# A change to a kernel

A Trainium2 kernel in raw Bass. Each change is traced through the code before it is run; then its result is given, and at the end why.

## The inputs

From the reference program:

~~~python
D_MODEL = 1024
BATCH = 1
SEQ = 512
DEPTH = 2
GRID_W = 64
CTX_LEN = 256
HEAD_DIM = 64
ROPE_THETA = 10000.0
EPS = 1e-6
Q_BLOCK = 128
A_Q_HEADS = 8
A_KV_HEADS = 2
A_WIDTH = A_Q_HEADS * HEAD_DIM
A_KV_WIDTH = A_KV_HEADS * HEAD_DIM
B_WIDTH = D_MODEL // 2
B_WINDOWS = (2, 4, 8, 16)
B_GROUPS = len(B_WINDOWS)
B_GROUP_W = B_WIDTH // B_GROUPS
EVEN_IN = A_WIDTH + 2 * A_KV_WIDTH + B_WIDTH
EVEN_MIX = A_WIDTH + B_WIDTH
C_Q_HEADS = 16
C_KV_HEADS = 4
C_WIDTH = C_Q_HEADS * HEAD_DIM
C_KV_WIDTH = C_KV_HEADS * HEAD_DIM
ODD_IN = C_WIDTH + 2 * C_KV_WIDTH
WINDOW = 128
N_SIDE = WINDOW // Q_BLOCK
BAND_BLOCKS = 2 * N_SIDE + 1
BAND_LEN = BAND_BLOCKS * Q_BLOCK
FFN_HIDDEN = int(math.ceil(8 * D_MODEL / 3 / 256)) * 256
N_EVEN = (DEPTH + 1) // 2
N_ODD = DEPTH // 2
DEPTH_2 = 1
CHUNK = 64
LEFT_CHUNKS = 8
BAND = (LEFT_CHUNKS + 1) * CHUNK
ATT_HEADS = 8
ATT_HEAD_DIM = 64
ATT_WIDTH = ATT_HEADS * ATT_HEAD_DIM
MAX_REL = 128
LRU_WIDTH = D_MODEL
LRU_BLOCKS = 16
N_SUB = 3
def setup_inputs(seed=0):
    out = dict(first_inputs(seed))
    for name, value in second_inputs(seed + 1).items():
        if name != "x":
            out[name + "_2"] = value
    return out
def setup_inputs(seed=0):
    import zlib
    import numpy as np
    out = dict(_drawn_inputs(seed))
    spreads = {}
    factors = {'g_pre_mix': 2.855,
     'g_post_ffn': 2.748,
     'we_q_gain': 8.0,
     'we_k_gain': 8.0,
     'wo_sink': 64.0,
     'norm_pre_2': 2.729,
     'norm_post_2': 3.616,
     'rel_bias_2': 3.744,
     'conv_b_2': 4.348,
     'lru_ba_2': 38.666,
     'lru_bx_2': 26.462}
    for name, (base, spread) in spreads.items():
        noise = np.random.default_rng([zlib.crc32(name.encode()), seed]).standard_normal(out[name].shape)
        drawn = base * np.exp(spread * noise) if base else spread * noise
        out[name] = __import__('jax').numpy.asarray(drawn.astype(out[name].dtype))
    for name, factor in factors.items():
        out[name] = (out[name] * factor).astype(out[name].dtype)
    return out
~~~

## The kernel

This version passes the check below. Parts that the changes do not touch are left out, as marked.

~~~python
from contextlib import ExitStack
import numpy as np
import concourse.bass as bass
from concourse import mybir
F32 = mybir.dt.float32
F32R = mybir.dt.float32r
ACT = mybir.ActivationFunctionType
ALU = mybir.AluOpType
AX = mybir.AxisListType
P = 128
D = 1024
KC = D // P
S, C = 512, 256
T = S + C
NQ = S // P
HD = 64
# ... lines 17 to 19 left out
NG = NH // 2
FFN_BLOCKS = 3 * NH
SCALE = HD ** -0.5
# ... lines 23 to 25 left out
RING = 4
BLK = 8 * P
POOL_W = (2, 4, 8, 16)
PAD = 16
UCOLS = PAD + S + 2 * PAD + C + PAD
# ... lines 31 to 35 left out
FIRST = {}
NBLK = 0
for _name, _count in STAGES:
    FIRST[_name] = NBLK
    NBLK += _count
MOD0, MOD1, MOD2, NMOD = 0, 48, 96, 168
MOD_FIRST, MOD_IN, MOD_OUT, MOD_TAIL, MOD_LATE, MOD_LAST = 16, 22, 42, 88, 98, 138
# ... lines 43 to 48 stand in the diff
          "l1_ffn_pre", "l1_ffn_post", "s0_pre", "s0_post", "s1_pre", "s1_post", "s2_pre", "s2_post"]
PASS_SEGS = {p: 2 if p[:2] == "l0" or p == "l1_mix_pre" else 1 for p in PASSES}
CONSTS = [("ident", [P]), ("blkones", [P]), ("cos", [S]), ("sin", [S]),
# ... lines 52 to 58 stand in the diff
def padded(cols):
    return (int(np.prod(cols)) + 7) // 8 * 8
# ... lines 61 to 63 left out
def before(name, kind=""):
    return sum(p.endswith(kind) for p in PASSES[:PASSES.index(name)])
# ... lines 66 to 68 left out
def write_program(nc, A, ctx):
    sems = {}
    def sem(name):
        if name not in sems:
            sems[name] = ctx.enter_context(nc.semaphore(name))
        return sems[name]
    X = 16512
# ... lines 76 to 79 left out
    WHL = H + 2 * KC * T * 4
    RAW = WHL + 2 * RING * BLK * 4
    MODRAW = RAW + RING * BLK * 4
    SCR = MODRAW + RING * BLK * 4
    CONST = SCR + 15360
    cursor = [CONST]
    def at(name, cols, off, dt=F32):
        return nc.alloc_sbuf_tensor_at(name, [P] + cols, dt, offset=off)
    def const(name, cols, dt=F32):
        t = at(name, cols, cursor[0], dt)
        cursor[0] += 4 * padded(cols)
        return t
# ... lines 92 to 99 left out
    modraw = at("modraw", [RING, BLK], MODRAW)
    c_rows, c2_row = modraw[:, 2:4, :], modraw[:, 3, :]
# ... lines 102 to 108 left out
    def part(name, cols):
        view = loaded[:, place[name]:place[name] + int(np.prod(cols))]
        if len(cols) == 1:
            return view
# ... lines 113 to 119 stand in the diff
    modv_a = [const("modv_l", [72]), const("modv_c", [72])]
    modv_b = [loaded[:, place[n]:place[n] + MOD1] for n in ("bmod", "edges")]
    c_cols = const("c_cols", [KC, 2])
    rms_t = const("rms_t", [T // 32])
    mod_acc = const("mod_acc", [8])
    vec_a = const("vec_a", [3, KC, 2])
# ... lines 126 to 132 stand in the diff
    dump = at("dump", [BLK], SCR + 11264)
    sq, rstd = at("sq", [2, S], SCR), at("rstd", [T], SCR + 4096)
# ... lines 135 to 143 stand in the diff
        for n, cols in (("q", [nq, tq]), ("k", [nk, tk]), ("v", [nv, wv])):
            for part in ("hi", "lo"):
# ... lines 146 to 158 left out
    ps = ctx.enter_context(nc.psum_tensor("ps", [P, 8, 512], F32))
    flat = ps[:].rearrange("p b n -> p (b n)")
    raw_landed = [sem(f"raw_landed{i}") for i in range(RING)]
    hi_ready, lo_ready = sem("hi_ready"), sem("lo_ready")
    w_used = sem("w_used")
# ... lines 164 to 170 stand in the diff
    mod_copied = sem("mod_copied")
    n_pair = sem("n_pair")
# ... lines 173 to 181 left out
    def load_block(sp, c, d=0):
        if c >= RING:
            sp.wait_ge(lo_ready, c - RING + 1 + d)
# ... lines 185 to 193 left out
    def split_lo(pool, c, d=0):
        if c >= NBLK:
            return
        pool.wait_ge(hi_ready, c + 1 + d)
        nc.gpsimd.tensor_tensor(w_lo[:, c % RING, :], raw[:, c % RING, :], w_hi[:, c % RING, :].bitcast(F32),
                                ALU.subtract).then_inc(lo_ready, 1)
# ... lines 200 to 220 left out
    def project_first(pe, x_hi, x_lo, c, outs, h_base, shared=()):
        pe.wait_ge(lo_ready, c + 2)
        for k in range(KC):
            pe.wait_ge(h_ready, h_base + k + 1)
            for b in range(2):
                mm = product(tiles(c + b)[k], (x_hi[:, k, :], x_lo[:, k, :]), outs[b], k == 0, k == 7)
                if k == KC - 1 and (b == 0 or not shared):
                    mm.then_inc(w_used, 1)
        if shared:
            project(x_hi, x_lo, c + 1, shared).then_inc(w_used, 1)
    def mods_of(c):
        tail = 2 * (KC + MOD_TAIL - MOD_FIRST)
        return (tail - 2 * (MOD_TAIL - c), 2) if c < MOD_TAIL else (tail + c - MOD_TAIL, 1)
    def load_mod(sp, c, i=0, n=0):
        ops, each = mods_of(c)
        slot, turn = (c - MOD_FIRST) % MOD_RING, (c - MOD_FIRST) // MOD_RING
        if turn > 0:
            sp.wait_ge(mod_ops, ops - (MOD_RING - 1) * each + i * (each * n))
        sp.dma_start(modraw[:, slot, :], A["mod_stream"][bass.ds(c - MOD_FIRST + i * n, 1)].rearrange("o p n -> (o p) n")
                     ).then_inc(mod_landed[slot], 16)
    def mod_block(dve, c, outs, where, i=0, n=0):
        ops, each = mods_of(c)
        slot, turn = (c - MOD_FIRST) % MOD_RING, (c - MOD_FIRST) // MOD_RING
        dve.wait_ge(mod_landed[slot], 16 * (turn + 1) + i * (n // MOD_RING * 16))
        for m in range(each):
# ... lines 246 to 251 stand in the diff
        for k in range(KC):
            first_there(pe, k)
            for j in range(KC):
                mm = nc.tensor.matmul(ps[:, 3, 2 * k:2 * k + 2], mod_pairs[k][:, 0, j * P:(j + 1) * P], c_cols[:, j, :],
                                      start=j == 0, stop=j == KC - 1)
        mm.then_inc(first_mods, 1)
    def first_scales(dve, chunks):
        for k in chunks:
            first_there(dve, k)
            for m in range(2):
                if k + m > 0:
                    dve.wait_ge(mod_ops, 2 * k + m)
                nc.vector.tensor_tensor_reduce(flat[:, 6 * 512:8 * 512], mod_pairs[k][:, 1, :], c_rows[:, m, :], 1.0, 0.0,
                                               ALU.mult, ALU.add, modv_a[0][:, 2 * k + m:2 * k + m + 1]
                                               ).then_inc(mod_ops, 1)
    def first_vectors(dve):
# ... lines 268 to 271 left out
        dve.wait_ge(mod_ops, 2 * KC)
# ... lines 273 to 278 left out
        ops, each = mods_of(c)
        first = MOD1 if c < MOD2 else MOD2
# ... lines 281 to 288 left out
        ops, each = mods_of(c1 - 1)
# ... lines 290 to 294 left out
    def vectors(dve, src, sub, slot, shift, scale, gate, res=1.0, nseg=2):
# ... lines 296 to 309 left out
        return sum(PAIRS[p] for p in PASSES[:PASSES.index(name)])
# ... lines 311 to 317 left out
        buf, last = square_buffer(name, k)
# ... lines 319 to 340 left out
    def norm_act(act, name, src, ready, blocks=()):
# ... lines 342 to 351 left out
        for (off, n), bank in zip(segs(2), banks):
# ... lines 353 to 369 left out
        for _ in range(WARM[PASS_SEGS[name]][after]):
# ... lines 371 to 390 left out
        bank = sum_bank(name, 0)
# ... lines 392 to 403 left out
    def pre_dve(dve, name, slot, dst_hi, dst_lo, make_vectors=None):
# ... lines 405 to 412 left out
        def low(j):
            dve.wait_ge(n_h, hb + j + 1)
            for si, (off, n) in enumerate(segs(PASS_SEGS[name])):
                ins = nc.vector.scalar_tensor_tensor(out=dst_lo[:, j, off:off + n], in0=scaled_chunk(j, si),
                                                     scalar=vec_b[:, slot, j, si:si + 1],
                                                     in1=dst_hi[:, j, off:off + n].bitcast(F32),
                                                     op0=ALU.add, op1=ALU.subtract)
            ins.then_inc(h_ready, 1)
            dve.wait_ge(h_ready, hb + j + 1)
# ... lines 422 to 437 left out
        added = len(DVE_ADDS) * before(name, "_post")
# ... lines 439 to 469 left out
        return dict(hi=at(tag + "hi", [2, n], HID, F32R), lo=at(tag + "lo", [2, n], HID + 8 * n, F32R),
                    silu=at(tag + "silu", [2, n], HID + 16 * n))
    FFN_BUFS = {1: ffn_buffers(1), 2: ffn_buffers(2)}
    def ffn(name, nseg, x, acc, post, mods=None):
        return dict(name=name, mods=mods, post=post, c0=FIRST[name], segs=segs(nseg), x=x, y=acc, h_base=8 * (before(post, "_pre") - 1), index=[
            "l0_ffn", "l1_ffn", "s_ffn1", "s_ffn2"].index(name), **FFN_BUFS[nseg])
# ... lines 476 to 499 left out
        first = [[(bank(0, si), off, n) for si, (off, n) in enumerate(f["segs"])] for bank in (gate_bank, up_bank)]
# ... lines 501 to 516 left out
                    mm = product(tiles(oa + b)[n], (f["hi"][:, b, :], f["lo"][:, b, :]),
                                 [(out_bank(f, n, si, last), off, w) for si, (off, w) in enumerate(f["segs"])], b == 0, b == 1)
# ... lines 519 to 583 left out
            ins = nc.vector.tensor_tensor(f["lo"][:, m % 2, off:off + n], up_bank(m % 2, si),
                                          f["hi"][:, m % 2, off:off + n].bitcast(F32), ALU.subtract)
# ... lines 586 to 627 left out
        def ready(eng, k):
            eng.wait_ge(sem(f["name"] + "_out_free"), CREDIT + KC * (NG - 1) + k + 1)
# ... lines 630 to 661 left out
        def ready(eng, k):
            eng.wait_ge(sem(name + "_y"), k + 1)
# ... lines 664 to 675 left out
        return dict(name=name, plan=in_plan(layer), c0=FIRST[name], norm=layer == 0,
                    **{s: sem(f"{name}_{s}") for s in ["out", "v_hi", "v_lo", "sh", "sin", "q", "hi", "lo"] + (
                        ["sq", "ss", "turn", "rms", "qn", "pads", "pool", "d_hi", "d_lo", "mix", "mix_hi", "mix_lo"]
                        if layer == 0 else [])})
# ... lines 680 to 691 left out
        plan, c0 = st["plan"], st["c0"]
# ... lines 693 to 737 left out
        plan, c0 = st["plan"], st["c0"]
# ... lines 739 to 807 left out
    def in_dve(dve, st, before_last=None):
        plan = st["plan"]
# ... lines 810 to 852 left out
    def pool_mean(dve, st, j, i):
        g = pool_group(j)
        dve.wait_ge(st["out"], i + 1)
        src, lo, hi = upad, 0, UCOLS
        for level in range(g + 1):
# ... lines 858 to 862 left out
            src = dst
        for first, n in ((PAD, S), (S + 3 * PAD, C)):
# ... lines 865 to 867 left out
        nc.vector.scalar_tensor_tensor(out=src[:, PAD:UCOLS - PAD], in0=src[:, PAD:UCOLS - PAD],
                                       scalar=1.0 / POOL_W[g], in1=upad[:, PAD:UCOLS - PAD], op0=ALU.mult,
                                       op1=ALU.subtract).then_inc(st["pool"], 1)
        dve.wait_ge(st["d_hi"], j + 1)
        nc.vector.tensor_tensor(d_lo[:, j % 2, 0:S], src[:, PAD:PAD + S], d_hi[:, j % 2, 0:S].bitcast(F32), ALU.subtract)
# ... lines 873 to 879 stand in the diff
                split_lo(pool, st["c0"] + i + RING)
            if kind == "qk":
                q, sh = qk_buf(st, j)
# ... lines 883 to 890 stand in the diff
                pool.wait_ge(st["lo"], j)
                for k, (a, b) in enumerate(((0, PAD), (PAD + S, S + 3 * PAD), (UCOLS - PAD, UCOLS))):
                    ins = nc.gpsimd.memset(upad[:, a:b], 0.0)
                ins.then_inc(st["pads"], 1)
    def pool_pe(pe, st):
        c = FIRST["l0_pool"]
        pe.wait_ge(lo_ready, c + 1)
        for n in range(4):
# ... lines 899 to 903 left out
            mm.then_inc(st["mix"] if n < 3 else w_used, 1)
    def pool_out_ready(eng, st, n):
        if n < 3:
            eng.wait_ge(st["mix"], n + 1)
        else:
            eng.wait_ge(w_used, FIRST["l0_pool"] + 1)
    def pool_act(act, st):
        for n in range(4):
            g = pool_group(n)
            pool_out_ready(act, st, n)
            for si, (off, w) in enumerate(segs(2)):
                ins = nc.scalar.activation(h_hi[:, 4 + g, off:off + w], pair(len(st["plan"]) + n, si, w), ACT.Copy,
                                           scale=pool_scale[:, g:g + 1])
            ins.then_inc(st["mix_hi"], 1)
        split_hi(act, FIRST["l0_pool"] + RING)
    def pool_dve(dve, st):
        for n in range(4):
            g = pool_group(n)
            dve.wait_ge(st["mix_hi"], n + 1)
            for si, (off, w) in enumerate(segs(2)):
                ins = nc.vector.scalar_tensor_tensor(out=h_lo[:, 4 + g, off:off + w],
                                                     in0=pair(len(st["plan"]) + n, si, w),
                                                     scalar=pool_scale[:, g:g + 1],
# ... lines 927 to 1157 stand in the diff
            for t in range(NQ):
                b0, b1 = max(t - 1, 0), min(t + 2, NQ)
                w = (b1 - b0) * P
                keys = [(0, S, C), (C, b0 * P, min(w, C))] + ([(2 * C, b0 * P + C, w - C)] if w > C else [])
# ... lines 1162 to 1164 left out
    def l1_extra(c, x):
        kc, t, b0, b1 = x[5]
        return [(C + (b - b0) * P, P) + ((ident_r[:, :], mask[:, :]) if b < t else (mask[:, :], ident_r[:, :]))
                for b in range(b0, b1) if b != t]
    l1_att = attention(
# ... lines 1170 to 1176 stand in the diff
        if t == 0:
            return [(0, P, ident[:, :], rel[:, head, P:2 * P])]
        return [((t - 1) * P, 2 * P, ident[:, :], rel[:, head, :])]
    s_att = attention(
# ... lines 1181 to 1187 stand in the diff
        "s_sig", "s_grs", "s_merged", "s_merged_hi", "s_merged_lo"))
    def bank_of(j, i):
        return flat[:, bass.ds(512 * j + i * (512 * RING), 512)]
    def s_in_pe(pe):
        c0 = FIRST["s_in"]
        project_first(pe, n_hi, n_lo, c0, [[(ps[:, i, :], 0, S)] for i in range(2)], 8 * before("s1_pre", "_pre"))
        for i in range(2, 8):
            pe.wait_ge(lo_ready, c0 + i + 1)
            if i >= 4:
                pe.wait_ge(s_lo, i - 3)
            project(n_hi, n_lo, c0 + i, [(ps[:, i % 4, :], 0, S)]).then_inc(w_used, 1)
        for i in range(4):
            c = c0 + 8 + i
            pe.wait_ge(lo_ready, c + 1)
# ... lines 1202 to 1207 left out
            mm.then_inc(w_used, 1)
# ... lines 1209 to 1342 left out
        def low(n):
            dve.wait_ge(rhi, n + 1)
            nc.vector.tensor_tensor(rec_l[:, n, :], rec[:, n % 2, :], rec_hi[:, n, :].bitcast(F32), ALU.subtract
                                    ).then_inc(rec_lo, 1)
            dve.wait_ge(rec_lo, n + 1)
# ... lines 1348 to 1403 left out
    def softplus_dve(dve):
# ... lines 1405 to 1408 left out
        nc.vector.tensor_scalar(sp_u[:], sp_e[:], 1.0, None, ALU.add).then_inc(sp_u_ready, 1)
# ... lines 1410 to 1423 left out
    def softplus_act(act):
        act.wait_ge(setup, 2)
        nc.scalar.activation(sp_e[:], sp_abs[:], ACT.Exp, scale=-1.0).then_inc(sp_exp, 1)
        act.wait_ge(sp_u_ready, 1)
        nc.scalar.activation(sp_l[:], sp_u[:], ACT.Ln).then_inc(sp_exp, 1)
    l0_in, l1_in = in_stage(0), in_stage(1)
    for st, name in ((l0_in, "l0_mix_pre"), (l1_in, "l1_mix_pre")):
# ... lines 1431 to 1440 stand in the diff
    s_ffn1 = ffn("s_ffn1", 1, (n_hi, n_lo), y1, "s0_post", ((), None, MOD_LAST, (2, 1), modv_a))
# ... lines 1442 to 1453 left out
    def _(sp):
# ... lines 1455 to 1466 left out
        sp.wait_ge(cact_ready, 2)
# ... lines 1468 to 1474 stand in the diff
        def ffn_stream(f):
            start, _, m0, each, _ = f["mods"]
# ... lines 1477 to 1483 left out
            def step(c, d, group, last):
                g, _, i = group
# ... lines 1486 to 1586 left out
        norm_act(act, "s2_post", stream_y1, ffn_y_ready(s_ffn2), ffn_last_blocks(s_ffn2))
# ... lines 1588 to 1594 stand in the diff
        def first_modulation(dve):
            first_scales(dve, range(SCALES_AHEAD, KC))
            first_vectors(dve)
# ... lines 1598 to 1608 stand in the diff
        out_dve(dve, "l0_out", y, "l0_mix_post", out_mods)
        mod_bias(dve, MOD_FIRST, MOD_OUT, modv_a, MOD0)
# ... lines 1611 to 1624 left out
        def masks(dve):
            dve.wait_ge(late_landed, 16)
            nc.vector.tensor_copy(mask[:], mask_raw[:])
            nc.vector.tensor_copy(ident_r[:], ident[:]).then_inc(sem("mask_ready"), 1)
# ... lines 1629 to 1648 left out
        vectors(dve, modv_a, 4, 0, 0, 1, 2, 0.5, nseg=1)
# ... lines 1650 to 1670 left out
    def _(pool):
        nc.gpsimd.memset(ones[:], 1.0)
        nc.gpsimd.memset(eps_col[:], EPS).then_inc(setup, 1)
        def stage(c0, c1):
            repeat(pool, c0 + RING, min(c1 + RING, NBLK), split_lo)
        def ffn_stage(f, pre_name, n):
            x_chunk(pool, before(pre_name, "_post"), DVE_ADDS[-1])
            x_chunk(pool, before(pre_name, "_post"), POOL_ADDS[-1])
            nc.gpsimd.memset(f["y"][:, :, 0:n], 0.0).then_inc(y_zero, 1)
# ... lines 1680 to 1704 stand in the diff
        post_pool(pool, "s2_post", y1)
    @block.tensor
    def _(pe):
        pe.wait_ge(setup, 1)
        pe.wait_ge(c_landed, 32)
        for i in range(2 * D // 512):
            mm = nc.tensor.matmul(ps[:, i, :], ones[0:1, :], c_line[:, i // 2, i % 2 * 512:(i % 2 + 1) * 512],
                                  start=True, stop=True)
        mm.then_inc(c_spread, 1)
# ... lines 1714 to 1719 left out
        def l0_free(pe):
            pe.wait_ge(l0_in["mix_lo"], 4)
# ... lines 1722 to 1777 left out
def kernel(**inputs):
# ... lines 1779 to 1781 left out
    def chunks(v):
        v = v.reshape(v.shape[:-1] + (v.shape[-1] // P, P))
        return np.moveaxis(v, -1, 0)
# ... lines 1785 to 1813 left out
    q0 = np.concatenate([heads(c, c + 4) for c in range(4)])
# ... lines 1815 to 1840 left out
    ident = np.eye(P, dtype=np.float32)
    blkones = (p[:, None] // HD == p[None, :] // HD).astype(np.float32)
# ... lines 1843 to 1846 left out
    cos = np.cos(ang).astype(np.float32)
    sin = (np.sin(ang) * np.where(p % 32 < 16, -1.0, 1.0)[:, None]).astype(np.float32)
    edges = np.ones((4, 2, 8), np.float32)
    for g, w in enumerate(POOL_W):
        for e in range(8):
            edges[g, 0, e] = w / (e + w - w // 2) if e < w // 2 else 1.0
            left = 7 - e
            edges[g, 1, e] = w / (w // 2 + min(left + 1, w - w // 2))
# ... lines 1855 to 1860 stand in the diff
    rb = a["rel_bias_2"][0]
    packed = dict(
# ... lines 1863 to 1869 stand in the diff
    off = 0
# ... lines 1871 to 1874 left out
    index = np.minimum(256 + p[:, None] - np.arange(2 * P)[None, :], 256)
    rel = np.ascontiguousarray(rb[:, index].transpose(1, 0, 2))
    def diagonal(w):
        out = np.zeros((P, KC, P), np.float32)
        out[0:HD, :, 0:HD] = w[0::2].transpose(1, 0, 2)
        out[HD:P, :, HD:P] = w[1::2].transpose(1, 0, 2)
        return out
# ... lines 1882 to 1896 left out
~~~

## The check

Each version is built for the chip and then run in the instruction-level simulator with its race detector on. The run must end, and the outputs must be finite and agree with the reference within bounds. A version can fail by a data race, a semaphore race, a deadlock, NaN or inf, wrong values, a read of memory that it has not written, or a refusal by the build. The simulator fills memory that was never written with NaN and refuses most reads of bytes that still belong to an earlier tile.

## Change 1, to the kernel above

~~~diff
--- before.py
+++ after.py
@@ -43,6 +43,7 @@
 SCALES_AHEAD = 2
 FIRST_SEMS = 4
 MOD_RING = 2
+HALVINGS = 10
 DVE_ADDS = (0, 2, 3, 5, 7)
 POOL_ADDS = tuple(k for k in range(KC) if k not in DVE_ADDS)
 PASSES = ["l0_mix_pre", "l0_mix_post", "l0_ffn_pre", "l0_ffn_post", "l1_mix_pre", "l1_mix_post",
@@ -52,7 +53,7 @@
           ("bmod", [NMOD]),
           ("gpre", [7, KC]), ("gpost", [7, KC]), ("qk_gain", [2]), ("pool_scale", [4]),
           ("edges", [4, 2, 8]),
-          ("nsink", [16]),
+          ("sinks", [16]),
           ("relc", [8]),
           ("conv_w", [KC, CONV]), ("conv_b", [KC]), ("lru_ba", [KC]), ("lru_bx", [KC]),
           ("lru_s8", [KC])]
@@ -113,7 +114,7 @@
         names = "abc"[:len(cols)]
         sizes = dict(zip(names, cols))
         return view.rearrange(f"p ({' '.join(names)}) -> p {' '.join(names)}", **sizes)
-    (ident, blkones, cos, sin, bmod, gpre, gpost, qk_gain, pool_scale, edges, nsink, relc, conv_w,
+    (ident, blkones, cos, sin, bmod, gpre, gpost, qk_gain, pool_scale, edges, sinks, relc, conv_w,
      conv_b, lru_ba, lru_bx, lru_s8) = (part(n, c) for n, c in CONSTS)
     ones = const("ones", [P])
     lru_n8 = const("lru_n8", [KC])
@@ -126,7 +127,7 @@
     vec_b = const("vec_b", [3, KC, 2])
     vec_g = const("vec_g", [3, KC, 2])
     eps_col, root_col = const("eps_col", [1]), const("root_col", [1])
-    smax, negm, rsum, esink, rinv = (const(n, [4]) for n in ("smax", "negm", "rsum", "esink", "rinv"))
+    negm, rsum, rinv = (const(n, [4]) for n in ("negm", "rsum", "rinv"))
     assert cursor[0] <= nc.sbuf_usable_end, (cursor[0], nc.sbuf_usable_end)
     nsq, tn = at("nsq", [2, T], SCR), at("tn", [2, T], SCR + 8 * T)
     n_rstd = at("n_rstd", [T], SCR + 16 * T)
@@ -135,9 +136,7 @@
     qn, qraw, tsh = at("qn", [T], SCR + 7168), at("qraw", [T], SCR + 10240), at("tsh", [S], SCR + 13312)
     upad, sA, sB = (at(n, [UCOLS], SCR + 4096 + i * UCOLS * 4) for i, n in enumerate(("upad", "sA", "sB")))
     prob = at("prob", [2, T], SCR)
-    qs_hi, qs_lo = at("qs_hi", [2, 2, P], RAW + 16 * T, F32R), at("qs_lo", [2, 2, P], RAW + 16 * T + 2048, F32R)
-    opair, dg = at("opair", [2, P], SCR + 10240), at("dg", [2, P], SCR + 11264)
-    dump_att = at("dump_att", [BLK], SCR + 6144)
+    opair, mod_prod = at("opair", [2, P], SCR + 10240), at("mod_prod", [BLK], SCR + 6144)
     pt_hi, pt_lo = at("pt_hi", [2, T], RAW, F32R), at("pt_lo", [2, T], RAW + 8 * T, F32R)
     def mixer_buffers(tag, off, nq, tq, nk, tk, nv, wv):
         out = []
@@ -164,7 +163,7 @@
     mod_landed = [sem(f"mod_landed{i}") for i in range(MOD_RING)]
     first_landed = [sem(f"mod_first_landed{k}") for k in range(FIRST_SEMS)]
     first_mods = sem("first_mods")
-    mod_ops = sem("mod_ops")
+    mod_ops, mod_halves = sem("mod_ops"), sem("mod_halves")
     x_landed, const_landed, late_landed = sem("x_landed"), sem("const_landed"), sem("late_landed")
     setup = sem("setup")
     c_landed, cact_ready = sem("c_landed"), sem("cact_ready")
@@ -246,6 +245,19 @@
             dve.wait_ge(mod_ops, ops + m + i * (each * n))
             nc.vector.tensor_tensor_reduce(where, modraw[:, slot, :], c_rows[:, m, :] if c < MOD2 else c2_row, 1.0, 0.0,
                                            ALU.mult, ALU.add, outs[m]).then_inc(mod_ops, 1)
+    def mod_block_pool(pool, c, outs):
+        ops, each = mods_of(c)
+        slot, turn = (c - MOD_FIRST) % MOD_RING, (c - MOD_FIRST) // MOD_RING
+        pool.wait_ge(mod_landed[slot], 16 * (turn + 1))
+        for m in range(each):
+            pool.wait_ge(mod_ops, ops + m)
+            nc.gpsimd.tensor_tensor(mod_prod[:], modraw[:, slot, :], c_rows[:, m, :], ALU.mult).then_inc(mod_halves, 1)
+            for j in range(HALVINGS):
+                pool.wait_ge(mod_halves, (ops + m - 2 * KC) * HALVINGS + j + 1)
+                n = BLK >> (j + 1)
+                last = j == HALVINGS - 1
+                nc.gpsimd.tensor_tensor(outs[m] if last else mod_prod[:, 0:n], mod_prod[:, 0:n], mod_prod[:, n:2 * n], ALU.add
+                                        ).then_inc(mod_ops if last else mod_halves, 1)
     def first_there(eng, k):
         eng.wait_ge(first_landed[k % FIRST_SEMS], 16 * (k // FIRST_SEMS + 1))
     def first_shifts(pe):
@@ -873,7 +885,7 @@
         nc.vector.tensor_tensor(d_lo[:, j % 2, S:T], src[:, S + 3 * PAD:S + 3 * PAD + C],
                                 d_hi[:, j % 2, S:T].bitcast(F32), ALU.subtract).then_inc(st["d_lo"], 1)
         dve.wait_ge(st["d_lo"], j + 1)
-    def in_pool(pool, st, before_last=None):
+    def in_pool(pool, st):
         j = 0
         for i, (kind, buf, n, gain, ns) in enumerate(st["plan"]):
             if st["norm"]:
@@ -883,8 +895,6 @@
                 pool.wait_ge(st["sh"], j + 1)
                 nc.gpsimd.tensor_tensor(sh[:, 0:S], sh[:, 0:S], sin[:, :], ALU.mult).then_inc(st["sin"], 1)
                 j += 1
-            if before_last and i == len(st["plan"]) - 1:
-                before_last(pool)
             if not st["norm"]:
                 split_lo(pool, st["c0"] + i + RING)
             if kind == "u" and n == 0:
@@ -927,231 +937,167 @@
                                                      in1=h_hi[:, 4 + g, off:off + w].bitcast(F32),
                                                      op0=ALU.mult, op1=ALU.subtract)
             ins.then_inc(st["mix_lo"], 1)
-    def attention(name, units, q, k, v, out, qchunk, kchunk, vcol, outchunk, next_block, extra=None, sink=None,
-                  unroll=False):
+    def attention(name, units, q, k, v, out, qchunk, kchunk, vcol, outchunk, next_block, ready, extra=None, sink=None):
+        whole = [(c, x) for c in range(ATT_ITERS) for x in units]
         groups = []
-        for x in units:
+        for _, x in whole:
             nb = len(x[4])
             groups.append([(0, (nb + 1) // 2), ((nb + 1) // 2, nb)] if nb > 1 else [(0, 1)])
         cum = [0]
         for g in groups:
             cum.append(cum[-1] + len(g))
-        return dict(name=name, units=units, q=q, k=k, v=v, out=out, qchunk=qchunk, kchunk=kchunk,
-                    vcol=vcol, outchunk=outchunk, extra=extra, sink=sink, groups=groups, cum=cum, nu=len(units), next=next_block, unroll=unroll, d_steps=3 if sink else 2,
+        return dict(name=name, units=whole, q=q, k=k, v=v, out=out, qchunk=qchunk, kchunk=kchunk, vcol=vcol,
+                    outchunk=outchunk, ready=ready, extra=extra, sink=sink, groups=groups, cum=cum, n=len(whole), next=next_block,
                     **{"s_" + s: sem(f"{name}_{s}") for s in (
-                        "staged", "qk", "negm", "p", "diag", "t", "hi", "lo", "pv", "o", "m_hi", "m_lo")})
+                        "qk", "negm", "p", "rinv", "t", "hi", "lo", "pv", "o", "ot", "m_hi", "m_lo")})
     ATT_ITERS = 4
-    M_BEHIND = 3
-    def att_loop(eng, a, body):
-        body(0, True, False)
-        if a["unroll"]:
-            for c in range(1, ATT_ITERS - 1):
-                body(c, False, False)
-        else:
-            with eng.Fori(0, ATT_ITERS - 2) as i:
-                body(i + 1, False, False)
-        body(ATT_ITERS - 1, False, True)
-    def ahead(a, c, u, last):
-        if u + 2 < a["nu"]:
-            return c, u + 2
-        return None if last else (c + 1, u + 2 - a["nu"])
-    def behind(a, c, u, first, n, size):
-        if u >= n:
-            return c, u - n
-        return None if first else (c - 1, size + u - n)
-    def score(u, col, n):
-        return flat[:, (u % 2) * 1024 + col:(u % 2) * 1024 + col + n]
+    def score(i, col, n):
+        return flat[:, (i % 2) * 1024 + col:(i % 2) * 1024 + col + n]
+    def score_width(a, i):
+        return P * len(a["units"][i][1][4]) + (1 if a["sink"] else 0)
+    def turned(g, b0, b1):
+        return ps[:, 4 + g, 0:(b1 - b0) * P]
+    def head_out(i):
+        return ps[:, 6 + i % 2, 0:HD]
+    PAIR_OUT = ps[:, 4, 3 * P:4 * P]
+    def pair_beside(i):
+        return (i - 3) // 2 if i >= 3 and i % 2 else None
     def att_pe(pe, a, free):
-        nu, cum = a["nu"], a["cum"]
-        def qk(c, u):
-            qt, half, _, keys, _, tag = a["units"][u]
-            if half == 0:
-                pe.wait_ge(a["s_staged"], c * (nu // 2) + qt + 1)
-            more = a["extra"](c, a["units"][u]) if a["extra"] else []
-            kc = a["kchunk"](c, a["units"][u])
+        def qk(i):
+            c, x = a["units"][i]
+            _, half, q0, keys, _, _ = x
+            a["ready"](pe, c, x)
+            rows = slice(half * HD, (half + 1) * HD)
+            qc, kc = a["qchunk"](c, x), a["kchunk"](c, x)
+            more = a["extra"](c, x) if a["extra"] else []
             for col, kcol, w in keys:
                 added = [m for m in more if col <= m[0] < col + w]
-                for i, (x, z) in enumerate(((0, 0), (0, 1), (1, 0))):
-                    mm = nc.tensor.matmul(score(u, col, w), (qs_hi, qs_lo)[x][:, qt % 2, half, :],
-                                          a["k"][z][:, kc, kcol:kcol + w], start=i == 0, stop=i == 2 and not added)
+                for j, (y, z) in enumerate(((0, 0), (0, 1), (1, 0))):
+                    mm = nc.tensor.matmul(score(i, col, w), a["q"][y][rows, qc, q0:q0 + P], a["k"][z][rows, kc, kcol:kcol + w],
+                                          start=j == 0, stop=j == 2 and not added)
                 for j, (mcol, mw, lhs, rhs) in enumerate(added):
-                    mm = nc.tensor.matmul(score(u, mcol, mw), lhs, rhs, start=False, stop=j == len(added) - 1)
+                    mm = nc.tensor.matmul(score(i, mcol, mw), lhs, rhs, start=False, stop=j == len(added) - 1)
+            if a["sink"]:
+                n = a["sink"](c, x)
+                mm = nc.tensor.matmul(score(i, score_width(a, i) - 1, 1), ones[:, :], sinks[:, n:n + 1], start=True, stop=True)
             mm.then_inc(a["s_qk"], 1)
-        def qk_next(c, u, n):
-            pe.wait_ge(a["s_p"], c * nu + u + 1)
-            qk(*n)
-        def turn(c, u, first):
-            pe.wait_ge(a["s_diag"], a["d_steps"] * (c * nu + u + 1))
-            for g, (b0, b1) in enumerate(a["groups"][u]):
-                if not (first and u == 0):
-                    pe.wait_ge(a["s_lo"], c * cum[-1] + cum[u] - len(a["groups"][u - 1]) + min(g + 1, len(a["groups"][u - 1])))
+        def pair_turn(p):
+            pe.wait_ge(a["s_o"], 2 * p + 2)
+            nc.tensor.transpose(PAIR_OUT, opair[:, p % 2, :], ident).then_inc(a["s_ot"], 1)
+        def turn(i):
+            pe.wait_ge(a["s_p"], i + 1)
+            for g, (b0, b1) in enumerate(a["groups"][i]):
+                if i > 0:
+                    pe.wait_ge(a["s_lo"], a["cum"][i - 1] + min(g + 1, len(a["groups"][i - 1])))
+                if g == 0 and pair_beside(i - 1) is not None:
+                    pe.wait_ge(a["s_m_lo"], pair_beside(i - 1) + 1)
+                if g == 0 and pair_beside(i) is not None:
+                    pair_turn(pair_beside(i))
                 for b in range(b0, b1):
-                    mm = nc.tensor.matmul(ps[:, 4 + g, (b - b0) * P:(b - b0 + 1) * P], prob[:, u % 2, b * P:(b + 1) * P],
-                                          dg[:, u % 2, :], start=True, stop=True)
+                    mm = nc.tensor.transpose(ps[:, 4 + g, (b - b0) * P:(b - b0 + 1) * P], prob[:, i % 2, b * P:(b + 1) * P], ident)
                 mm.then_inc(a["s_t"], 1)
-        def values(c, u, first):
-            x = a["units"][u]
-            if not (first and u < 2):
-                pe.wait_ge(a["s_o"], c * nu + u - 1)
-            nb = len(x[4])
-            for g, (b0, b1) in enumerate(a["groups"][u]):
-                pe.wait_ge(a["s_lo"], c * cum[-1] + cum[u] + g + 1)
+        def values(i):
+            c, x = a["units"][i]
+            if i >= 2:
+                pe.wait_ge(a["s_o"], i - 1)
+            blocks = x[4]
+            for g, (b0, b1) in enumerate(a["groups"][i]):
+                pe.wait_ge(a["s_lo"], a["cum"][i] + g + 1)
                 for b in range(b0, b1):
-                    for i, (z, p) in enumerate(((0, 0), (0, 1), (1, 0))):
-                        mm = nc.tensor.matmul(ps[0:HD, 6 + u % 2, 0:P], a["v"][z][:, x[4][b], a["vcol"](c, x)],
-                                              (pt_hi, pt_lo)[p][:, u % 2, b * P:(b + 1) * P], start=b == 0 and i == 0,
-                                              stop=b == nb - 1 and i == 2)
+                    for j, (p, z) in enumerate(((0, 0), (0, 1), (1, 0))):
+                        mm = nc.tensor.matmul(head_out(i), (pt_hi, pt_lo)[p][:, i % 2, b * P:(b + 1) * P],
+                                              a["v"][z][:, blocks[b], a["vcol"](c, x)], start=b == 0 and j == 0,
+                                              stop=b == len(blocks) - 1 and j == 2)
             mm.then_inc(a["s_pv"], 1)
-        def body(c, first, last):
-            for u in range(nu):
-                n = ahead(a, c, u, last)
-                if n:
-                    qk_next(c, u, n)
-                turn(c, u, first)
-                n = behind(a, c, u, first, 1, nu)
-                if n:
-                    values(*n, first)
-            if last:
-                values(c, nu - 1, False)
         free(pe)
-        qk(0, 0)
-        qk(0, 1)
-        att_loop(pe, a, body)
+        qk(0)
+        qk(1)
+        for i in range(a["n"]):
+            if i + 2 < a["n"]:
+                pe.wait_ge(a["s_p"], i + 1)
+                qk(i + 2)
+            turn(i)
+            if i >= 1:
+                values(i - 1)
+        values(a["n"] - 1)
+        pe.wait_ge(a["s_m_lo"], a["n"] // 2 - 1)
+        pair_turn(a["n"] // 2 - 1)
     def att_act(act, a):
-        nu, cum = a["nu"], a["cum"]
-        def exps(c, u):
-            act.wait_ge(a["s_negm"], (2 if a["sink"] else 1) * (c * nu + u + 1))
-            x = a["units"][u]
-            w = P * len(x[4])
-            e = u % 4
-            ins = nc.scalar.activation(prob[:, u % 2, 0:w], score(u, 0, w), ACT.Exp,
-                                       bias=negm[:, e:e + 1], accum_out=rsum[:, e:e + 1])
-            if a["sink"]:
-                ins = nc.scalar.activation(esink[:, e:e + 1], nsink[:, a["sink"](c, x)], ACT.Exp, scale=-1.0,
-                                           bias=negm[:, e:e + 1])
-            ins.then_inc(a["s_p"], 1)
-        def out(c, u):
-            p, half = u // 2, a["units"][u][1]
-            act.wait_ge(a["s_pv"], c * nu + u + 1)
-            if half == 0 and not (first_pair(c) and p < 2):
-                act.wait_ge(a["s_m_lo"], c * (nu // 2) + p - 1)
-            nc.scalar.activation(opair[half * HD:(half + 1) * HD, p % 2, :], ps[0:HD, 6 + u % 2, 0:P], ACT.Copy
-                                 ).then_inc(a["s_o"], 1)
-            if half == 1:
-                act.wait_ge(a["s_o"], c * nu + u + 1)
-                x = a["units"][u]
-                nc.scalar.activation(a["out"][0][:, a["outchunk"](c, x), x[2]:x[2] + P], opair[:, p % 2, :], ACT.Copy
-                                     ).then_inc(a["s_m_hi"], 1)
-        def first_pair(c):
-            return isinstance(c, int) and c == 0
-        def body(c, first, last):
-            for u in range(nu):
-                if not (first and u < 2):
-                    act.wait_ge(a["s_pv"], c * nu + u - 1)
-                for g, (b0, b1) in enumerate(a["groups"][u]):
-                    act.wait_ge(a["s_t"], c * cum[-1] + cum[u] + g + 1)
-                    nc.scalar.activation(pt_hi[:, u % 2, b0 * P:b1 * P], ps[:, 4 + g, 0:(b1 - b0) * P], ACT.Copy
-                                         ).then_inc(a["s_hi"], 1)
-                n = ahead(a, c, u, last)
-                if n:
-                    exps(*n)
-                n = behind(a, c, u, first, 1, nu)
-                if n:
-                    out(*n)
-            if last:
-                out(c, nu - 1)
-        exps(0, 0)
-        exps(0, 1)
+        def exps(i):
+            act.wait_ge(a["s_negm"], i + 1)
+            w, e = score_width(a, i), i % 4
+            nc.scalar.activation(prob[:, i % 2, 0:w], score(i, 0, w), ACT.Exp, bias=negm[:, e:e + 1],
+                                 accum_out=rsum[:, e:e + 1]).then_inc(a["s_p"], 1)
+        def out(i):
+            p, half = i // 2, i % 2
+            act.wait_ge(a["s_pv"], i + 1)
+            act.wait_ge(a["s_rinv"], i + 1)
+            if half == 0 and p >= 2:
+                act.wait_ge(a["s_ot"], p - 1)
+            nc.scalar.activation(opair[:, p % 2, half * HD:(half + 1) * HD], head_out(i), ACT.Copy,
+                                 scale=rinv[:, i % 4:i % 4 + 1]).then_inc(a["s_o"], 1)
+        def mixed_hi(p):
+            c, x = a["units"][2 * p]
+            act.wait_ge(a["s_ot"], p + 1)
+            nc.scalar.activation(a["out"][0][:, a["outchunk"](c, x), x[2]:x[2] + P], PAIR_OUT, ACT.Copy
+                                 ).then_inc(a["s_m_hi"], 1)
+        exps(0)
+        exps(1)
         act.wait_ge(lo_ready, a["next"] + RING)
-        att_loop(act, a, body)
-    def att_dve(dve, a, beside=None):
-        nu, cum = a["nu"], a["cum"]
-        def row_max(c, u):
-            dve.wait_ge(a["s_qk"], c * nu + u + 1)
-            x = a["units"][u]
-            e = u % 4
-            if not a["sink"]:
-                nc.vector.reduce_max(negm[:, e:e + 1], score(u, 0, P * len(x[4])), AX.X, negate=True
-                                     ).then_inc(a["s_negm"], 1)
-                return
-            nc.vector.reduce_max(smax[:, e:e + 1], score(u, 0, P * len(x[4])), AX.X).then_inc(a["s_negm"], 1)
-            dve.wait_ge(a["s_negm"], 2 * (c * nu + u) + 1)
-            nc.vector.tensor_scalar(negm[:, e:e + 1], smax[:, e:e + 1], -1.0, nsink[:, a["sink"](c, x)], ALU.mult, ALU.min
-                                    ).then_inc(a["s_negm"], 1)
-        def low(c, u, g):
-            b0, b1 = a["groups"][u][g]
-            dve.wait_ge(a["s_hi"], c * cum[-1] + cum[u] + g + 1)
-            nc.vector.tensor_tensor(pt_lo[:, u % 2, b0 * P:b1 * P], ps[:, 4 + g, 0:(b1 - b0) * P],
-                                    pt_hi[:, u % 2, b0 * P:b1 * P].bitcast(F32), ALU.subtract).then_inc(a["s_lo"], 1)
-        def diagonal(c, u):
-            e, done = u % 4, a["d_steps"] * (c * nu + u)
-            dve.wait_ge(a["s_p"], c * nu + u + 1)
-            if a["sink"]:
-                nc.vector.tensor_tensor(rsum[:, e:e + 1], rsum[:, e:e + 1], esink[:, e:e + 1], ALU.add
-                                        ).then_inc(a["s_diag"], 1)
-                dve.wait_ge(a["s_diag"], done + 1)
-            nc.vector.reciprocal(rinv[:, e:e + 1], rsum[:, e:e + 1]).then_inc(a["s_diag"], 1)
-            dve.wait_ge(a["s_diag"], done + a["d_steps"] - 1)
-            nc.vector.tensor_scalar(dg[:, u % 2, :], ident, rinv[:, e:e + 1], None, ALU.mult).then_inc(a["s_diag"], 1)
-        def body(c, first, last):
-            for u in range(nu):
-                if u + 1 < nu:
-                    diagonal(c, u + 1)
-                elif not last:
-                    diagonal(c + 1, 0)
-                n = ahead(a, c, u, last)
-                if n:
-                    row_max(*n)
-                for g in range(len(a["groups"][u])):
-                    low(c, u, g)
-                if beside and (first or last):
-                    beside(c, u)
-        row_max(0, 0)
-        row_max(0, 1)
-        diagonal(0, 0)
-        att_loop(dve, a, body)
-    def att_stage(pool, a, c, qt, first):
-        x = a["units"][2 * qt]
-        if not (first and qt < 2):
-            pool.wait_ge(a["s_qk"], c * a["nu"] + 2 * qt - 2)
-        n = a["qchunk"](c, x)
-        for t, src in ((qs_hi, a["q"][0]), (qs_lo, a["q"][1])):
-            for half in range(2):
-                ins = nc.gpsimd.tensor_tensor(t[:, qt % 2, half, :], src[:, n, x[2]:x[2] + P].bitcast(F32),
-                                              blkones[:, half * HD:half * HD + 1].to_broadcast([P, P]), ALU.mult)
-        ins.then_inc(a["s_staged"], 1)
-    def att_pool_first(pool, a, ready):
-        ready(pool)
-        pool.wait_ge(lo_ready, a["next"] + (RING - 1 - a["next"]) % RING + 1)
-        for qt in range(2):
-            att_stage(pool, a, 0, qt, True)
-    def att_pool(pool, a):
-        nt = a["nu"] // 2
-        def m_lo(c, p):
-            pool.wait_ge(a["s_m_hi"], c * nt + p + 1)
-            x = a["units"][2 * p]
+        for i in range(a["n"]):
+            if i >= 2:
+                act.wait_ge(a["s_pv"], i - 1)
+            for g, (b0, b1) in enumerate(a["groups"][i]):
+                act.wait_ge(a["s_t"], a["cum"][i] + g + 1)
+                if g == 0 and pair_beside(i) is not None:
+                    mixed_hi(pair_beside(i))
+                nc.scalar.activation(pt_hi[:, i % 2, b0 * P:b1 * P], turned(g, b0, b1), ACT.Copy).then_inc(a["s_hi"], 1)
+            if i + 2 < a["n"]:
+                exps(i + 2)
+            if i >= 1:
+                out(i - 1)
+        out(a["n"] - 1)
+        mixed_hi(a["n"] // 2 - 1)
+    def att_dve(dve, a):
+        def row_max(i):
+            dve.wait_ge(a["s_qk"], i + 1)
+            nc.vector.reduce_max(negm[:, i % 4:i % 4 + 1], score(i, 0, score_width(a, i)), AX.X, negate=True
+                                 ).then_inc(a["s_negm"], 1)
+        def inverse(i):
+            dve.wait_ge(a["s_p"], i + 1)
+            nc.vector.reciprocal(rinv[:, i % 4:i % 4 + 1], rsum[:, i % 4:i % 4 + 1]).then_inc(a["s_rinv"], 1)
+        def low(i, g):
+            b0, b1 = a["groups"][i][g]
+            dve.wait_ge(a["s_hi"], a["cum"][i] + g + 1)
+            nc.vector.tensor_tensor(pt_lo[:, i % 2, b0 * P:b1 * P], turned(g, b0, b1),
+                                    pt_hi[:, i % 2, b0 * P:b1 * P].bitcast(F32), ALU.subtract).then_inc(a["s_lo"], 1)
+        def mixed_lo(p):
+            c, x = a["units"][2 * p]
             n = a["outchunk"](c, x)
-            nc.gpsimd.tensor_tensor(a["out"][1][:, n, x[2]:x[2] + P], opair[:, p % 2, :],
+            dve.wait_ge(a["s_m_hi"], p + 1)
+            nc.vector.tensor_tensor(a["out"][1][:, n, x[2]:x[2] + P], PAIR_OUT,
                                     a["out"][0][:, n, x[2]:x[2] + P].bitcast(F32), ALU.subtract).then_inc(a["s_m_lo"], 1)
-        def body(c, first, last):
-            for qt in range(nt):
-                if not (first and qt < 2):
-                    att_stage(pool, a, c, qt, first)
-                n = behind(a, c, qt, first, M_BEHIND, nt)
-                if n:
-                    m_lo(*n)
-            if last:
-                for p in range(nt - M_BEHIND, nt):
-                    m_lo(c, p)
-        att_loop(pool, a, body)
+        row_max(0)
+        row_max(1)
+        inverse(0)
+        for i in range(a["n"]):
+            if i + 1 < a["n"]:
+                inverse(i + 1)
+            if i + 2 < a["n"]:
+                row_max(i + 2)
+            for g in range(len(a["groups"][i])):
+                low(i, g)
+                if g == 0 and pair_beside(i) is not None:
+                    mixed_lo(pair_beside(i))
+        mixed_lo(a["n"] // 2 - 1)
     def m_done(eng, a):
-        eng.wait_ge(a["s_m_lo"], ATT_ITERS * a["nu"] // 2)
+        eng.wait_ge(a["s_m_lo"], a["n"] // 2)
     l0_att = attention(
         "l0_att",
         [(t, half, t * P, [(0, 0, S), (S, S, C)] if t < NQ else [(0, S, C)], list(range(6)) if t < NQ else [4, 5], None)
          for t in range(T // P) for half in range(2)],
         l0_qkv[0:2], l0_qkv[2:4], l0_qkv[4:6], (h_hi, h_lo), lambda c, x: c, lambda c, x: 0,
-        lambda c, x: slice(x[1] * HD, (x[1] + 1) * HD), lambda c, x: c, FIRST["l0_out"])
+        lambda c, x: slice(x[1] * HD, (x[1] + 1) * HD), lambda c, x: c, FIRST["l0_out"], lambda pe, c, x: None)
     def l1_units():
         units = []
         for kc in range(2):
@@ -1170,7 +1116,8 @@
         "l1_att", l1_units(), l1_qkv[0:2], l1_qkv[2:4], l1_qkv[4:6], (n_hi, n_lo),
         lambda c, x: c * 2 + x[5][0], lambda c, x: x[5][0],
         lambda c, x: slice((2 * x[5][0] + x[1]) * HD, (2 * x[5][0] + x[1] + 1) * HD), lambda c, x: c * 2 + x[5][0],
-        FIRST["l1_out"], extra=l1_extra, sink=lambda c, x: bass.ds(c * 4 + 2 * x[5][0] + x[1], 1))
+        FIRST["l1_out"], lambda pe, c, x: pe.wait_ge(l1_in["lo"], 2 + c * 2 + x[5][0] + 1), extra=l1_extra,
+        sink=lambda c, x: c * 4 + 2 * x[5][0] + x[1])
     def s_extra(c, x):
         t = x[0]
         head = c * 2 + x[1]
@@ -1181,7 +1128,7 @@
         "s_att", [(t, half, t * P, [(0, 0, (t + 1) * P)], list(range(t + 1)), None) for t in range(NQ) for half in range(2)],
         s_qkv[0:2], s_qkv[2:4], s_qkv[4:6], (o_hi, o_lo), lambda c, x: c, lambda c, x: c,
         lambda c, x: slice(c * P + x[1] * HD, c * P + (x[1] + 1) * HD), lambda c, x: c, FIRST["s_atto"],
-        extra=s_extra, unroll=True)
+        lambda pe, c, x: None, extra=s_extra)
     s_hi, s_lo, rel_landed = sem("s_in_hi"), sem("s_in_lo"), sem("rel_landed")
     att_done, gated, rec_lo = sem("s_att_done"), sem("s_gated"), sem("s_rec_lo")
     s_sig, s_grs, merged, merged_hi, merged_lo = (sem(n) for n in (
@@ -1431,10 +1378,9 @@
         st["h_base"] = 8 * before(name, "_pre")
     l0_ffn = ffn("l0_ffn", 2, (h_hi, h_lo), y, "l0_ffn_post", (range(MOD_OUT, MOD1), modv_a, MOD1, (2, 2), modv_b))
     l1_ffn = ffn("l1_ffn", 1, (n_hi, n_lo), y1, "l1_ffn_post", ((), None, MOD_LATE, (2, 2), modv_a))
-    ATT_MODS = (2, 5, 8)
     OUT_MODS = [3] * 4 + [2] * 4
     OUT_MODS_1 = [2, 2, 2, 1, 1, 1, 1, 0]
-    assert 2 * len(ATT_MODS) == MOD_IN - MOD_FIRST and sum(OUT_MODS) == MOD_OUT - MOD_IN and sum(OUT_MODS_1) == MOD_LATE - MOD_TAIL
+    assert sum(OUT_MODS) == MOD_OUT - MOD_IN and sum(OUT_MODS_1) == MOD_LATE - MOD_TAIL
     def mods_beside(plan, c0, n):
         c = c0 + sum(plan[:n])
         return range(c, c + plan[n])
@@ -1468,7 +1414,7 @@
         load_block(sp, 2)
         load_block(sp, 3)
         def attention_stream(a):
-            sp.wait_ge(a["s_pv"], ATT_ITERS * a["nu"])
+            sp.wait_ge(a["s_pv"], a["n"])
         def stage(name):
             count = dict(STAGES)[name]
             repeat(sp, FIRST[name] + RING, min(FIRST[name] + count + RING, NBLK), load_block)
@@ -1588,7 +1534,6 @@
     @block.vector
     def _(dve):
         dve.wait_ge(const_landed, 16)
-        nc.vector.tensor_scalar(nsink[:], nsink[:], -1.0, None, ALU.mult)
         nc.vector.tensor_scalar(qk_gain[:, 0:1], qk_gain[:, 0:1], SCALE, None, ALU.mult)
         dve.wait_ge(cact_ready, 2)
         first_scales(dve, range(SCALES_AHEAD))
@@ -1598,11 +1543,7 @@
         pre_dve(dve, "l0_mix_pre", 0, h_hi, h_lo, first_modulation)
         in_dve(dve, l0_in)
         pool_dve(dve, l0_in)
-        def att_mods(c, u):
-            if u in ATT_MODS:
-                c = MOD_FIRST + (0 if c == 0 else len(ATT_MODS)) + ATT_MODS.index(u)
-                mod_block(dve, c, [modv_a[m][:, c:c + 1] for m in range(2)], dump_att[:])
-        att_dve(dve, l0_att, att_mods)
+        att_dve(dve, l0_att)
         def out_mods(n):
             for c in mods_beside(OUT_MODS, MOD_IN, n):
                 mod_block(dve, c, [modv_a[m][:, c:c + 1] for m in range(2)], dump[:])
@@ -1680,25 +1621,21 @@
             stage(f["c0"], f["c0"] + FFN_BLOCKS)
         repeat(pool, 0, RING, split_lo)
         in_pool(pool, l0_in)
-        att_pool_first(pool, l0_att, lambda eng: eng.wait_ge(l0_in["lo"], 5))
         split_lo(pool, FIRST["l0_pool"] + RING)
-        att_pool(pool, l0_att)
+        for c in range(MOD_FIRST, MOD_IN):
+            mod_block_pool(pool, c, [modv_a[m][:, c:c + 1] for m in range(2)])
         stage(FIRST["l0_out"], FIRST["l0_ffn"])
         post_pool(pool, "l0_mix_post", y)
         ffn_stage(l0_ffn, "l0_ffn_pre", T)
         post_pool(pool, "l0_ffn_post", y)
-        in_pool(pool, l1_in, lambda pool: att_pool_first(pool, l1_att, lambda eng: eng.wait_ge(l1_in["lo"], 4)))
-        att_pool(pool, l1_att)
+        in_pool(pool, l1_in)
         stage(FIRST["l1_out"], FIRST["l1_ffn"])
         post_pool(pool, "l1_mix_post", y1)
         ffn_stage(l1_ffn, "l1_ffn_pre", S)
         post_pool(pool, "l1_ffn_post", y1)
         ffn_stage(s_ffn1, "s0_pre", S)
         post_pool(pool, "s0_post", y1)
-        stage(FIRST["s_in"], FIRST["s_atto"] - 1)
-        att_pool_first(pool, s_att, lambda eng: eng.wait_ge(s_lo, 4))
-        split_lo(pool, FIRST["s_atto"] + RING - 1)
-        att_pool(pool, s_att)
+        stage(FIRST["s_in"], FIRST["s_atto"])
         stage(FIRST["s_atto"], FIRST["s_ffn2"])
         post_pool(pool, "s1_post", y1)
         ffn_stage(s_ffn2, "s2_pre", S)
@@ -1855,6 +1792,8 @@
     prev = np.where(p[None, :] >= p[:, None], 0.0, MASKED)
     def rows(v):
         return np.broadcast_to(v.reshape(1, -1), (P, v.size))
+    def first_row(v):
+        return np.concatenate([v.reshape(1, -1), np.zeros((P - 1, v.size), np.float32)])
     gp = np.stack([a["g_pre_mix"][0], a["g_pre_ffn"][0], a["g_pre_mix"][1], a["g_pre_ffn"][1], *a["norm_pre_2"][0]])
     gq = np.stack([a["g_post_mix"][0], a["g_post_ffn"][0], a["g_post_mix"][1], a["g_post_ffn"][1], *a["norm_post_2"][0]])
     sink = a["wo_sink"][0][[8 * (ci % 2) + 4 * half + ci // 2 for ci in range(8) for half in range(2)]]
@@ -1863,7 +1802,7 @@
         ident=ident, blkones=blkones, cos=cos, sin=sin,
         bmod=chunks(np.concatenate([a["b_mod"][0], a["b_mod"][1], a["b_ada_2"][0]])), gpre=chunks(gp), gpost=chunks(gq),
         qk_gain=np.stack([np.tile(a["we_q_gain"][0], 2), np.tile(a["we_k_gain"][0], 2)], axis=1),
-        pool_scale=chunks(a["we_pool_scale"][0]), edges=rows(edges), nsink=rows(sink), relc=rows(rb[:, 256]),
+        pool_scale=chunks(a["we_pool_scale"][0]), edges=rows(edges), sinks=first_row(sink), relc=rows(rb[:, 256]),
         conv_w=np.moveaxis(chunks(a["conv_w_2"][0]), 1, 2), conv_b=chunks(a["conv_b_2"][0]),
         lru_ba=chunks(a["lru_ba_2"][0]), lru_bx=chunks(a["lru_bx_2"][0]), lru_s8=chunks(a["lru_lambda_2"][0]))
     consts = np.zeros((P, PACKED), np.float32)
~~~

### Trace

1. The diff, in order.
   - `HALVINGS = 10`; the `nsink` constant becomes `sinks`.
   - `smax`, `esink`, `qs_hi/lo`, `dg` and `dump_att` go; `mod_prod` takes SCR+6144.
   - `mod_halves` and `mod_block_pool` are added; `in_pool` loses `before_last`.
   - Attention is rewritten: fully unrolled, q read directly by 64-row halves, plain transposes, outputs with queries on partitions, `opair` transposed into `PAIR_OUT` (bank 4, columns 384..511), low parts on DVE, the sink as a score column.
   - `ready` callbacks replace staging; six modulation blocks move from DVE to Pool; the host packs `first_row(sink)`.

2. Space in SCR. `prob` is 2*768*4 = 6144 bytes, 0..6144. `mod_prod` is 4096, 6144..10240. `opair` is 1024, 10240..11264. `dump` starts at 11264. These are disjoint, and the constant area shrinks.

3. `mod_block_pool` counts. `mods_of`: tail = 2*(8+88-16) = 160; c=16 gives ops 16, c=21 gives 26, c=22 gives 28. Each operation adds 1 (product) + 9 (non-last halvings) = 10 to `mod_halves`. For c=16, m=0 the waits are 1..10; for m=1, 11..20; for c=21, m=1, index 11, they are 111..120. At j=9, n = 1024>>10 = 1, so `outs[m]` is [P,1] from columns 0 and 1. The next product overwrites `mod_prod` only after `mod_ops >= ops + m`. Closed.

4. Is `mod_ops` shared safely by two engines? DVE supplies the first 16, Pool waits for 16 and supplies 17..28, and DVE's `mod_block` for c=22 waits for 28. SP at c=18 waits for 20-2 = 18, both operations of c=16. `c_rows` was read by DVE before count 16, so it is written. Increments are serialised.

5. Does `mod_prod` overwrite live scratch at its start? `upad`, `sA` and `sB` cover SCR+4096..14080. Pool first runs `split_lo(pool, FIRST["l0_pool"] + RING)`, which waits for `hi_ready` from ACT's `split_hi` at the end of `pool_act`. That follows `w_used` for the mixing matmuls, hence the pooled means. Ordered. At its end, `tn` (SCR+6144) overlaps. DVE's `out_mods` cannot pass before count 28, but the lines of `square_buffer` and `out_dve` are left out, so first use of that range is not visible. No printed line contradicts the order.

6. QK operands. Both sides use `rows` 0:64 or 64:128, so the contraction is 64 from the same start partition. The removed staging masked q with `blkones` over 128 rows, so the sum is the same. Extras then accumulate with start=False into the same columns.

7. Readiness after staging is gone. In l0, Pool's `pool.wait_ge(st["lo"], j)` with j=5 precedes the pads, and the pooled path leads to `mix_lo`, on which `l0_free` waits for 4. In l1, ready waits for 2 + c*2 + kc + 1, 3 up to 10. In the s layer, PE has already waited for `s_lo` up to 4 (i=7: 7-3). K readiness there is in the left-out `free`, as before. Buffer release: ACT still waits `lo_ready, a["next"] + RING` before writing `pt_hi` over RAW, and SP waits for all `s_pv`.

8. Sink column. l1 has at most 5 blocks: width 641, column 640 in the pair's second bank; with 4 blocks, column 512. The start=True matmul there comes after the other groups in that bank stopped; the Trainium skill's PSUM page says that start clears bits and not data. ones.T @ sinks sums rows, row 0 the sink and the rest zero. The maximum and `accum_out` include the column, so `negm` and `rsum` are right without `esink`. Index n is a Python integer now. `prob` holds 768 columns.

9. Bank 4. Group 0 has at most 3 blocks, 384 columns, so `PAIR_OUT` is beside it. Unit 3: PE runs pair_turn(0), then the group-0 transposes, then `s_t`. ACT waits `s_t`, then `s_ot`, reads the pair, reads group 0 and raises `s_hi`. DVE `low` waits `s_hi`, then `mixed_lo` waits `s_m_hi`. Does unit 4's transpose collide with these reads? It waits `s_lo` for unit 3 group 0 and, since pair_beside(3)=0, `s_m_lo >= 1`. ACT and DVE never read bank 4 together, since DVE starts after `s_hi` and ACT goes on to bank 5. Closed. Transposes overwrite, so shared bits do not matter.

10. Other banks. qk(i+2) waits `s_p >= i+1`, which follows the row maximum through `s_negm`. head_out alternates banks 6 and 7; values(i) waits `s_o >= i-1`, the read of i-2. exps(i+2) follows all `s_t` of unit i, freeing `prob`. `pt_hi` for i waits `s_pv >= i-1`.

11. Progress. pair_turn(0) in PE turn 3 needs `s_o >= 2`: out(1) is in ACT loop 2 and needs values(1), in PE loop 2 after turn(2). ACT loop 2 needs exps(4), DVE row_max(4) and qk(4), all earlier in their loops. A middle unit, out(4) in ACT loop 5, needs `s_ot >= 1`, met at turn 3. Last in l0, n=48: pair_beside(47)=22; afterwards `s_m_lo >= 23`, pair 23, with `s_o >= 48`. ACT and DVE end with the same pair. `m_done` waits for 24. No cycle.

12. Small columns. `rinv[i%4]` is read by out(i) in ACT loop i+1; inverse(i+4) needs `s_p >= i+5`, issued in ACT loop i+2. The Trainium skill states that ScalarE's queue is strict FIFO. `rsum` is reused at i+4 only after DVE passed inverse(i) and row_max(i+4).

13. Values. pt is [keys, queries], the stationary operand; v is [keys, 64]; output is [queries, 64] in fp32. ACT scales per query by `rinv`, and the fp32 transpose restores [head dim, queries] with half order intact. DVE's low part has one PSUM input. GpSimd touches SBUF only. All new forms are legal.

14. Weighing: no fault followed to the end. The riskiest new access is Pool's `mod_prod` against later scratch, with DVE's `mod_ops` 28 wait as the closing line on the printed side; next is `PAIR_OUT`, closed by the `s_m_lo` wait in `turn`. The forecast is a pass, with some doubt left to unprinted scratch users.

Verdict before the run: it passes the check (chance of passing: 77 in 100).

### Result

The version passed the check. It also gave the right result on a Trainium2 chip.

## Why change 1 passed

A near version failed with a data race:

~~~text
PsumBankConflict: PSUM bank conflict (core 0): Activation READ(ps) and the earlier PE WRITE(ps) both use PSUM bank 6, partitions 0-31, and nothing orders them: the earlier instruction is PE instruction #809 and engine Activation is only synchronized with PE instructions through #808.
Prior Instruction I-10151 :  PE Matmult wait:S[l0_att_o]>=2 out=[dt.float32@ps_set+3328:[[4096, 128], [1, 128]]] in=[dt.float32@loaded_69_set:[[1728, 128], [1, 128]], dt.float32@opair_98_set:[[256, 128], [1, 128]]] start_tensor_calc=True stop_tensor_calc=True is_transpose=True tile_size=(128, 128) tile_position=(0, 0)  update:S[l0_att_ot]++1
[cut]
~~~

From that version to this one (the hunks that bear on the fault; 4 others are left out):

~~~diff
--- before.py
+++ after.py
@@ -960,6 +960,7 @@
     def head_out(i):
         return ps[:, 6 + i % 2, 0:HD]
-    def pair_out(p):
-        return ps[:, 6 + p % 2, 2 * P:3 * P]
+    PAIR_OUT = ps[:, 4, 3 * P:4 * P]
+    def pair_beside(i):
+        return (i - 3) // 2 if i >= 3 and i % 2 else None
     def att_pe(pe, a, free):
         def qk(i):
@@ -981,4 +982,7 @@
                 mm = nc.tensor.matmul(score(i, score_width(a, i) - 1, 1), ones[:, :], sinks[:, n:n + 1], start=True, stop=True)
             mm.then_inc(a["s_qk"], 1)
+        def pair_turn(p):
+            pe.wait_ge(a["s_o"], 2 * p + 2)
+            nc.tensor.transpose(PAIR_OUT, opair[:, p % 2, :], ident).then_inc(a["s_ot"], 1)
         def turn(i):
             pe.wait_ge(a["s_p"], i + 1)
@@ -986,4 +990,8 @@
                 if i > 0:
                     pe.wait_ge(a["s_lo"], a["cum"][i - 1] + min(g + 1, len(a["groups"][i - 1])))
+                if g == 0 and pair_beside(i - 1) is not None:
+                    pe.wait_ge(a["s_m_lo"], pair_beside(i - 1) + 1)
+                if g == 0 and pair_beside(i) is not None:
+                    pair_turn(pair_beside(i))
                 for b in range(b0, b1):
                     mm = nc.tensor.transpose(ps[:, 4 + g, (b - b0) * P:(b - b0 + 1) * P], prob[:, i % 2, b * P:(b + 1) * P], ident)
@@ -1017,7 +1020,6 @@
             if i >= 1:
                 values(i - 1)
-            if i >= 3 and i % 2:
-                pair_turn((i - 3) // 2)
         values(a["n"] - 1)
+        pe.wait_ge(a["s_m_lo"], a["n"] // 2 - 1)
         pair_turn(a["n"] // 2 - 1)
     def att_act(act, a):
@@ -1048,4 +1050,6 @@
             for g, (b0, b1) in enumerate(a["groups"][i]):
                 act.wait_ge(a["s_t"], a["cum"][i] + g + 1)
+                if g == 0 and pair_beside(i) is not None:
+                    mixed_hi(pair_beside(i))
                 nc.scalar.activation(pt_hi[:, i % 2, b0 * P:b1 * P], turned(g, b0, b1), ACT.Copy).then_inc(a["s_hi"], 1)
             if i + 2 < a["n"]:
@@ -1087,7 +1088,6 @@
             for g in range(len(a["groups"][i])):
                 low(i, g)
-            if i >= 5 and i % 2:
-                mixed_lo((i - 5) // 2)
-        mixed_lo(a["n"] // 2 - 2)
+                if g == 0 and pair_beside(i) is not None:
+                    mixed_lo(pair_beside(i))
         mixed_lo(a["n"] // 2 - 1)
     def m_done(eng, a):
~~~

The place most easily broken is the pair transpose in PSUM. The near version put it at `ps[:, 6 + p % 2, 2 * P:3 * P]` and ran `pair_turn((i - 3) // 2)` after `values(i - 1)`. For p=0 that is offset 6*512+256 = 3328, the `ps_set+3328` of the message: bank 6, which also holds `head_out(i)` for even units. PE waited only for `S[l0_att_o]>=2`. The unordered Activation read is likely `out(2)`, which waits for `s_pv` 3 from `values(2)`, issued just before #809; the message as printed reports an Activation read of bank 6 but not which instruction makes it. Disjoint columns do not help: the Trainium skill's PSUM page makes the collision rule bank by quadrant, and measures it on trn2.

Here `PAIR_OUT = ps[:, 4, 3 * P:4 * P]` lies beside group 0, and bank 4 changes hands as one unit. Before the write, `turn(3)` waits for `s_lo` of unit 2's group 0, which follows both its readers. ACT's `mixed_hi` and `pt_hi` copy precede `s_hi`; DVE's `low` and `mixed_lo` follow it. Before PE writes bank 4 again, `turn(4)` waits for `s_lo` and for `pe.wait_ge(a["s_m_lo"], pair_beside(i - 1) + 1)`, here 1. The last pair, 23, waits for `s_m_lo` 23 and follows `values(47)`.

The trace in hindsight. Step 9 decided it: it ran unit 3 into unit 4 and closed every bank 4 reader by `s_lo` and `s_m_lo`; the recount agrees. Step 11's figures (48 units, pair 22 at unit 47, then `s_o` 48) also recount.

Step 14 ranked `mod_prod` above `PAIR_OUT`; the near version failed on the pair transpose's PSUM bank. Step 5's later scratch users, step 7's l0 `j=5` (the plan is unprinted) and the s-layer `free` rested on left-out lines. The simulator pass settles those for the check, and the right result on the chip shows no harm in that run.

To carry over. When a kernel moves a small PE result into a PSUM bank shared with another tile, list every ScalarE and VectorE read or write of that whole bank, not only of its columns, and find what orders each against the new write.
